# A change to a kernel

A Trainium2 kernel in Tile for eight cores. Each change is traced through the code before it is run; then its result is given, and at the end why.

## The inputs

From the reference program:

~~~python
D_MODEL = 2048
BATCH = 1
SEQ = 256
DEPTH = 1
POOL_WIDTH = D_MODEL // 2
POOL_WINDOWS = (2, 4, 8, 16)
POOL_GROUP = POOL_WIDTH // len(POOL_WINDOWS)
LRU_WIDTH = D_MODEL // 2
LRU_HEADS = 8
LRU_HEAD_DIM = LRU_WIDTH // LRU_HEADS
CONV_WIDTH = 4
LRU_C = 8.0
MIX_WIDTH = POOL_WIDTH + LRU_WIDTH
IN_PROJ_WIDTH = POOL_WIDTH + 2 * LRU_WIDTH
PEER_HEADS = 8
PEER_N_KEYS = 128
PEER_N_EXPERTS = PEER_N_KEYS * PEER_N_KEYS
PEER_D_KEY = 256
PEER_HALF = PEER_D_KEY // 2
PEER_TOPK = 16
PEER_CHUNK = 128
EPS = 1e-6
kernel_name = "hybrid_pool_rglru_peer_block"
_drawn_inputs = setup_float32
def setup_float32(seed: int = 0) -> dict:
    key = jax.random.key(0)
    ks = jax.random.split(key, 24)
    L = DEPTH
    f32 = jnp.float32
    def nrm(k, shape, scale):
        return jax.random.normal(k, shape, f32) * scale
    a0 = jax.random.uniform(ks[12], (L, LRU_WIDTH), f32, 0.9, 0.999) ** (1.0 / LRU_C)
    lru_lambda = jnp.log(a0) - jnp.log1p(-a0)
    return {
        "x": nrm(ks[0], (BATCH, SEQ, D_MODEL), 1.0),
        "norm1_g": 1.0 + nrm(ks[1], (L, D_MODEL), 0.02),
        "w_in": nrm(ks[2], (L, D_MODEL, IN_PROJ_WIDTH), D_MODEL ** -0.5),
        "pool_w": nrm(ks[3], (L, len(POOL_WINDOWS), POOL_GROUP, POOL_GROUP), POOL_GROUP ** -0.5),
        "pool_b": nrm(ks[4], (L, len(POOL_WINDOWS), POOL_GROUP), 0.01),
        "pool_scale": 1.0 + nrm(ks[5], (L, POOL_WIDTH), 0.02),
        "conv_w": nrm(ks[6], (L, CONV_WIDTH, LRU_WIDTH), CONV_WIDTH ** -0.5),
        "conv_b": nrm(ks[7], (L, LRU_WIDTH), 0.01),
        "gate_a_w": nrm(ks[8], (L, LRU_HEADS, LRU_HEAD_DIM, LRU_HEAD_DIM), LRU_HEAD_DIM ** -0.5),
        "gate_a_b": nrm(ks[9], (L, LRU_HEADS, LRU_HEAD_DIM), 0.01),
        "gate_x_w": nrm(ks[10], (L, LRU_HEADS, LRU_HEAD_DIM, LRU_HEAD_DIM), LRU_HEAD_DIM ** -0.5),
        "gate_x_b": nrm(ks[11], (L, LRU_HEADS, LRU_HEAD_DIM), 0.01),
        "lru_lambda": lru_lambda,
        "w_out": nrm(ks[13], (L, MIX_WIDTH, D_MODEL), MIX_WIDTH ** -0.5),
        "norm2_g": 1.0 + nrm(ks[14], (L, D_MODEL), 0.02),
        "peer_wq": nrm(ks[15], (L, D_MODEL, PEER_HEADS * PEER_D_KEY), D_MODEL ** -0.5),
        "peer_keys1": nrm(ks[16], (L, PEER_HEADS, PEER_N_KEYS, PEER_HALF), PEER_HALF ** -0.5),
        "peer_keys2": nrm(ks[17], (L, PEER_HEADS, PEER_N_KEYS, PEER_HALF), PEER_HALF ** -0.5),
        "peer_u": nrm(ks[18], (L, PEER_N_EXPERTS, D_MODEL), D_MODEL ** -0.5),
        "peer_v": nrm(ks[19], (L, PEER_N_EXPERTS, D_MODEL), PEER_HEADS ** -0.5),
        "norm_f_g": 1.0 + nrm(ks[20], (D_MODEL,), 0.02),
    }
def setup_float32(seed=0):
    import zlib
    import numpy as np
    out = dict(_drawn_inputs(seed))
    spreads = {}
    factors = {'pool_b': 4.14,
     'pool_scale': 2.853,
     'gate_a_b': 64.0,
     'gate_x_b': 64.0,
     'norm_f_g': 8.265,
     'conv_b': 4.642,
     'norm2_g': 4.314}
    for name, (base, spread) in spreads.items():
        noise = np.random.default_rng([zlib.crc32(name.encode()), seed]).standard_normal(out[name].shape)
        drawn = base * np.exp(spread * noise) if base else spread * noise
        out[name] = __import__('jax').numpy.asarray(drawn.astype(out[name].dtype))
    for name, factor in factors.items():
        out[name] = (out[name] * factor).astype(out[name].dtype)
    return out
def setup_inputs():
    return {k: jnp.asarray(v).astype(jnp.bfloat16) for k, v in setup_float32(0).items()}
~~~

## The kernel

This version passes the check below.

~~~python
import concourse.bass as bass
from concourse import mybir
BF = mybir.dt.bfloat16
F32 = mybir.dt.float32
U16 = mybir.dt.uint16
U32 = mybir.dt.uint32
ALU = mybir.AluOpType
ACTF = mybir.ActivationFunctionType
AX = mybir.AxisListType
RANK = ("core_a", "core_b", "hbm")
GROUPS = [list(range(8))]
EPS = 1e-6
NEG = -3.0e38
def input_shard_spec():
    return {
        "pool_w": (None, ("core_a", "core_b"), None, "hbm"),
        "pool_b": (None, ("core_a", "core_b"), "hbm"),
        "pool_scale": (None, RANK),
        "conv_w": (None, None, RANK),
        "conv_b": (None, RANK),
        "gate_a_w": (None, RANK, None, None),
        "gate_a_b": (None, RANK, None),
        "gate_x_w": (None, RANK, None, None),
        "gate_x_b": (None, RANK, None),
        "lru_lambda": (None, RANK),
        "w_out": (None, None, RANK),
        "peer_wq": (None, None, RANK),
        "peer_keys1": (None, RANK, None, None),
        "peer_keys2": (None, RANK, None, None),
        "peer_u": (None, RANK, None),
    }
def allgather(tc, out, in_, pattern, sizes=None, stream=None):
    from concourse.kernels.custom_comms import mesh
    mesh.tile_mesh_einops_device(
        tc, out, in_, repeat=pattern, sizes=sizes, replica_groups=GROUPS, stream=stream
    )
def alltoall(tc, out, in_, pattern, sizes=None, stream=None):
    from concourse.kernels.custom_comms import mesh
    mesh.tile_mesh_einops_device(
        tc, out, in_, rearrange=pattern, sizes=sizes, replica_groups=GROUPS, stream=stream
    )
def kernel(tc, ins, outs):
    nc = tc.nc
    ET = mybir.EngineType
    with (
        tc.tile_pool(name="sb", bufs=1) as sb,
        tc.tile_pool(name="ps", bufs=1, space=bass.MemoryType.PSUM) as ps,
    ):
        pid = nc.partition_id()
        with tc.manual_schedule(engines={ET.PE, ET.Activation, ET.DVE, ET.Pool, ET.SP}):
            body(tc, nc, sb, ps, pid, ins, outs)
def body(tc, nc, sb, ps, pid, ins, outs):
    V, S, T, G = nc.vector, nc.scalar, nc.tensor, nc.gpsimd
    def tile(shape, dt, name, tag=None, bufs=None):
        return sb.tile(shape, dt, name=name, tag=tag or name, bufs=bufs)
    def ps_t(shape, dt, name):
        return ps.tile(shape, dt, name=name, tag="T", bufs=2)
    def ps_m(shape, dt, name):
        return ps.tile(shape, dt, name=name, tag="M", bufs=2)
    def ps_a(shape, dt, name):
        return ps.tile(shape, dt, name=name, tag="A", bufs=4)
    def after(inst, mark):
        tc.add_manual_dep(inst, mark.name,
                          mybir.DependencyInfo(mybir.DependencyClass.Sync, mybir.DependencyReason.DATA),
                          reason="paced load")
    marks = tile([128, 4], F32, "marks")
    x_d = ins["x"][0]
    x = tile([128, 2, 2048], BF, "x", "slotX")
    for a in range(2):
        nc.sync.dma_start(out=x[:, a], in_=x_d[a * 128 : (a + 1) * 128, :])
    pr1 = tile([16, 128], BF, "pr1")
    pr2 = tile([10, 128], BF, "pr2")
    pr3 = tile([32, 128], BF, "pr3")
    S.dma_start(out=pr1[:], in_=ins["norm1_g"][0].rearrange("(k p) -> k p", p=128))
    S.dma_start(out=pr2[0:4], in_=ins["conv_w"][0])
    S.dma_start(out=pr2[4:5], in_=ins["conv_b"][:, :])
    S.dma_start(out=pr2[7:8], in_=ins["lru_lambda"][:, :])
    idf = tile([128, 128], F32, "idf")
    idb = tile([128, 128], BF, "idb")
    G.memset(idf[:], 0.0)
    G.affine_select(out=idf[:], in_=idf[:], compare_op=ALU.not_equal, fill=1.0, base=0,
                    pattern=[[-1, 128]], channel_multiplier=1)
    V.tensor_copy(out=idb[:], in_=idf[:])
    wtab = tile([128, 8], F32, "wtab")
    for g in range(4):
        G.memset(wtab[:, 2 * g : 2 * g + 2], float(2 << g))
    wcol = tile([128, 1], F32, "wcol")
    L = tile([128, 13, 256], F32, "L", "slotL")
    val, pm = L[:, 9:11], L[:, 11:13]
    tpos, P = tile([128, 17], F32, "tpos"), tile([128, 2, 256], BF, "P")
    G.iota(tpos[:], pattern=[[1, 17]], base=1, channel_multiplier=0, allow_small_or_imprecise_dtypes=True)
    G.tensor_copy(out=wcol[:], in_=wtab[:, bass.ds(pid, 1)])
    G.iota(val, pattern=[[-128, 2], [1, 256]], base=0, channel_multiplier=-1, allow_small_or_imprecise_dtypes=True)
    V.tensor_scalar(out=tpos[:], in0=tpos[:], scalar1=wcol[:], scalar2=None, op0=ALU.min)
    V.reciprocal(out=tpos[:], in_=tpos[:])
    rw = tpos[:, 16:17]
    V.tensor_scalar(out=tpos[:, 0:16], in0=tpos[:, 0:16], scalar1=wcol[:], scalar2=None, op0=ALU.mult)
    G.dma_start(out=pr2[5:6], in_=ins["gate_a_b"][0])
    G.dma_start(out=pr2[6:7], in_=ins["gate_x_b"][0])
    G.dma_start(out=pr2[8:9], in_=ins["pool_b"][0])
    G.dma_start(out=pr2[9:10], in_=ins["pool_scale"][:, :])
    wis = [tile([128, 8, 512], BF, f"wi{kh}", f"slotB{kh}") for kh in range(2)]
    wi_d = ins["w_in"][0].rearrange("(k p) c -> p k c", p=128)
    gw = tile([128, 2, 128], BF, "gw")
    pw = tile([128, 2, 128], BF, "pw")
    def load_wi(c0, c1, off):
        for kh in range(2):
            nc.sync.dma_start(out=wis[kh][:, :, c0:c1], in_=wi_d[:, kh * 8 : kh * 8 + 8, off])
    load_wi(256, 384, bass.ds(pid * 128 + 1024, 128))
    nc.sync.dma_start(out=gw[:, 0], in_=ins["gate_a_w"][0, 0])
    nc.sync.dma_start(out=gw[:, 1], in_=ins["gate_x_w"][0, 0])
    load_wi(0, 256, bass.ds((pid // 2) * 256, 256))
    nc.sync.dma_start(out=pw[:], in_=ins["pool_w"][0, 0].rearrange("(i p) j -> p i j", p=128))
    load_wi(384, 512, bass.ds(pid * 128 + 2048, 128))
    u_d = ins["peer_u"][0]
    u_st = {}
    def load_u(j, mark=None):
        jp, i = divmod(j, 2)
        if i == 0:
            tag = {3: "slotB0", 4: "slotB1"}.get(jp, "slotU")
            u_st[jp] = tile([128, 2, 2048], BF, f"u{jp}", tag, 3 if tag == "slotU" else None)
        d = nc.sync.dma_start(out=u_st[jp][:, i], in_=u_d[j * 128 : (j + 1) * 128, :])
        if mark is not None:
            after(d.ins, mark)
    load_u(0)
    load_u(1)
    wo = tile([128, 16, 256], BF, "wo", "slotO")
    nc.sync.dma_start(out=wo[:], in_=ins["w_out"][0].rearrange("(k p) c -> p k c", p=128))
    x_own = tile([128, 2, 256], BF, "x_own")
    nc.sync.dma_start(
        out=x_own[:], in_=x_d.rearrange("(a p) d -> p a d", p=128)[:, :, bass.ds(pid * 256, 256)]
    )
    nc.sync.dma_start(out=pr3[0:16], in_=ins["norm2_g"][0].rearrange("(k p) -> k p", p=128))
    nc.sync.dma_start(out=pr3[16:32], in_=ins["norm_f_g"][:].rearrange("(k p) -> k p", p=128))
    def warm(n, name):
        w = ps_m([128, 128], F32, name)
        for _ in range(n):
            T.matmul(w[:], lhsT=idb[:], rhs=idb[:], start=True, stop=True)
    pc = tile([128, 64], F32, "pc")
    g1c, g2c, gfc = pc[:, 0:16], pc[:, 32:48], pc[:, 48:64]
    cw = [pc[:, 16 + i : 17 + i] for i in range(4)]
    cb, gab, gxb, lam, pb, psc = (pc[:, 20 + i : 21 + i] for i in range(6))
    warm(18, "w0")
    p1 = ps_m([128, 16], BF, "p1")
    T.transpose(p1[:], pr1[:], idb[0:16, 0:16])
    V.tensor_copy(out=g1c, in_=p1[:])
    xg = tile([128, 16, 256], BF, "xg", "slotH", 1)
    ss = tile([128, 2], F32, "ss")
    r1 = tile([128, 2], F32, "r1")
    junk = tile([128, 2, 2048], BF, "junk", "slotO2")
    col = tile([128, 12], F32, "col")
    ab, ey, w1, lw, dd, ls = (col[:, i : i + 1] for i in range(6))
    p2 = ps_m([128, 10], BF, "p2")
    for a in range(2):
        S.activation(out=junk[:, a], in_=x[:, a], func=ACTF.Square, accum_out=ss[:, a : a + 1])
    for a in range(2):
        for h in range(2):
            tp = ps_t([128, 8, 128], BF, f"xT{a}{h}")
            for i in range(8):
                k = h * 8 + i
                T.transpose(tp[:, i], x[:, a, k * 128 : (k + 1) * 128], idb[:])
            V.tensor_tensor(out=xg[:, h * 8 : h * 8 + 8, a * 128 : (a + 1) * 128], in0=tp[:],
                            in1=g1c[:, h * 8 : h * 8 + 8].unsqueeze(2).to_broadcast([128, 8, 128]), op=ALU.mult)
    V.tensor_scalar(out=r1[:], in0=ss[:], scalar1=1.0 / 2048, scalar2=EPS, op0=ALU.mult, op1=ALU.add)
    T.transpose(p2[:], pr2[:], idb[0:10, 0:10])
    warm(4, "w1")
    nhalf = tile([128, 2], F32, "nhalf")
    G.memset(nhalf[:], -0.5)
    onesf = tile([128, 128], F32, "onesf")
    G.memset(onesf[:], 1.0)
    onesb = tile([128, 128], BF, "onesb")
    G.memset(onesb[:], 1.0)
    epsc = tile([128, 1], F32, "epsc")
    G.memset(epsc[:], EPS)
    def rstd(out, ss_ap):
        S.activation(out=out, in_=ss_ap, func=ACTF.Sqrt, scale=1.0 / 2048, bias=epsc[:])
        V.reciprocal(out=out, in_=out)
    pn = L[:, 7:9]
    G.tensor_scalar(out=pm, in0=val, scalar1=wcol[:], scalar2=rw, op0=ALU.is_lt, op1=ALU.mult)
    G.tensor_scalar(out=pn, in0=val, scalar1=0.0, scalar2=None, op0=ALU.is_ge)
    G.tensor_tensor(out=pm, in0=pm, in1=pn, op=ALU.mult)
    G.tensor_tensor(out=pm[:, 0, 0:16], in0=pm[:, 0, 0:16], in1=tpos[:, 0:16], op=ALU.mult)
    G.tensor_tensor(out=r1[:], in0=r1[:], in1=nhalf[:], op=ALU.pow)
    G.tensor_scalar(out=pn, in0=val, scalar1=0.0, scalar2=-1.0, op0=ALU.is_equal, op1=ALU.mult)
    G.tensor_tensor(out=P[:], in0=pm, in1=pn, op=ALU.add)
    V.tensor_copy(out=pc[:, 16:26], in_=p2[:])
    V.tensor_scalar(out=ab, in0=lam, scalar1=-1.0, scalar2=None, op0=ALU.mult)
    V.tensor_tensor(out=ab, in0=ab, in1=lam, op=ALU.min)
    S.activation(out=ey, in_=ab, func=ACTF.Exp)
    dgs = []
    for a in range(2):
        dg = tile([128, 128], F32, f"dg{a}")
        V.tensor_scalar(out=dg[:], in0=idf[:], scalar1=r1[:, a : a + 1], scalar2=None, op0=ALU.mult)
        dgs.append(dg)
    V.tensor_scalar(out=w1, in0=ey, scalar1=1.0, scalar2=None, op0=ALU.add)
    lru_ps = ps_a([128, 256], F32, "lru_ps")
    rb_ps = ps_m([128, 256], F32, "rb_ps")
    def lru_mm(kh):
        for k in range(kh * 8, kh * 8 + 8):
            T.matmul(lru_ps[:], lhsT=wis[kh][:, k % 8, 256:384], rhs=xg[:, k], start=k == 0, stop=k == 15)
    lru_mm(0)
    for a in range(2):
        T.matmul(rb_ps[:, a * 128 : (a + 1) * 128], lhsT=onesf[:], rhs=dgs[a][:], start=True, stop=True)
    lru_mm(1)
    rb1 = tile([128, 256], F32, "rb1")
    S.copy(out=rb1[:], in_=rb_ps[:])
    S.activation(out=lw, in_=w1, func=ACTF.Ln)
    S.activation(out=col[:, 10:11], in_=w1, func=ACTF.Tanh)
    up_ps = [ps_a([128, 256], F32, f"up_ps{a}") for a in range(2)]
    def pool_mm(kh):
        for k in range(kh * 8, kh * 8 + 8):
            for a in range(2):
                T.matmul(up_ps[a][:], lhsT=xg[:, k, a * 128 : (a + 1) * 128], rhs=wis[kh][:, k % 8, 0:256],
                         start=k == 0, stop=k == 15)
    xpad = tile([128, 3 + 256], F32, "xpad")
    V.memset(xpad[:, 0:3], 0.0)
    xc, ta, tx, aa, tn, a2, hs, gg = (L[:, i] for i in range(8))
    V.tensor_tensor(out=xpad[:, 3:], in0=lru_ps[:], in1=rb1[:], op=ALU.mult)
    V.tensor_scalar(out=xc, in0=xpad[:, 0:256], scalar1=cw[0], scalar2=cb, op0=ALU.mult, op1=ALU.add)
    for k in range(1, 4):
        V.scalar_tensor_tensor(out=xc, in0=xpad[:, k : k + 256], scalar=cw[k], in1=xc, op0=ALU.mult, op1=ALU.add)
    xcb = tile([128, 256], BF, "xcb")
    S.copy(out=xcb[:], in_=xc)
    V.tensor_scalar(out=dd, in0=w1, scalar1=-1.0, scalar2=1e-30, op0=ALU.add, op1=ALU.add)
    V.reciprocal(out=dd, in_=dd)
    V.scalar_tensor_tensor(out=lw, in0=lw, scalar=1e-30, in1=dd, op0=ALU.add, op1=ALU.mult)
    V.tensor_tensor(out=lw, in0=lw, in1=ey, op=ALU.mult)
    V.tensor_scalar(out=ls, in0=lam, scalar1=0.0, scalar2=None, op0=ALU.min)
    V.tensor_tensor(out=ls, in0=ls, in1=lw, op=ALU.subtract)
    ls4, nls4, hga, hgx = (col[:, 6 + i : 7 + i] for i in range(4))
    V.tensor_scalar(out=hga, in0=gab, scalar1=0.5, scalar2=None, op0=ALU.mult)
    V.tensor_scalar(out=hgx, in0=gxb, scalar1=0.5, scalar2=None, op0=ALU.mult)
    V.tensor_scalar(out=ls4, in0=ls, scalar1=4.0, scalar2=None, op0=ALU.mult)
    V.tensor_scalar(out=nls4, in0=ls, scalar1=-4.0, scalar2=None, op0=ALU.mult)
    pool_mm(0)
    ga_ps = ps_m([128, 256], F32, "ga_ps")
    T.matmul(ga_ps[:], lhsT=gw[:, 0], rhs=xcb[:], start=True, stop=True)
    gx_ps = ps_m([128, 256], F32, "gx_ps")
    T.matmul(gx_ps[:], lhsT=gw[:, 1], rhs=xcb[:], start=True, stop=True)
    pool_mm(1)
    S.activation(out=ta, in_=ga_ps[:], func=ACTF.Tanh, scale=0.5, bias=hga)
    S.activation(out=aa, in_=ta, func=ACTF.Exp, scale=ls4, bias=ls4)
    S.activation(out=tn, in_=ta, func=ACTF.Tanh, scale=nls4, bias=nls4)
    S.activation(out=tx, in_=gx_ps[:], func=ACTF.Tanh, scale=0.5, bias=hgx)
    V.tensor_tensor(out=a2, in0=aa, in1=aa, op=ALU.mult)
    V.scalar_tensor_tensor(out=tn, in0=a2, scalar=1.0, in1=tn, op0=ALU.add, op1=ALU.mult)
    S.activation(out=tn, in_=tn, func=ACTF.Sqrt)
    us = tile([128, 2, 256], BF, "us")
    for a in range(2):
        V.tensor_scalar(out=us[:, a], in0=up_ps[a][:], scalar1=r1[:, a : a + 1], scalar2=None, op0=ALU.mult)
    V.scalar_tensor_tensor(out=tx, in0=tx, scalar=1.0, in1=xc, op0=ALU.add, op1=ALU.mult)
    gat_ps = ps_a([128, 256], F32, "gat_ps")
    def gate_mm(kh):
        for k in range(kh * 8, kh * 8 + 8):
            T.matmul(gat_ps[:], lhsT=wis[kh][:, k % 8, 384:512], rhs=xg[:, k], start=k == 0, stop=k == 15)
    gate_mm(0)
    dps = ps_m([128, 2, 256], F32, "dps")
    for i in range(2):
        for a in range(2):
            T.matmul(dps[:, i], lhsT=us[:, a, i * 128 : (i + 1) * 128], rhs=P[:, a], start=a == 0, stop=a == 1)
    gate_mm(1)
    dT = tile([128, 2, 256], BF, "dT")
    S.copy(out=dT[:], in_=dps[:])
    S.activation(out=col[:, 10:11], in_=col[:, 10:11], func=ACTF.Gelu_apprx_tanh)
    yp_ps = ps_m([128, 256], F32, "yp_ps")
    for i in range(2):
        T.matmul(yp_ps[:], lhsT=pw[:, i], rhs=dT[:, i], start=i == 0, stop=i == 1)
    V.scalar_tensor_tensor(out=tx, in0=tx, scalar=0.5, in1=tn, op0=ALU.mult, op1=ALU.mult)
    V.tensor_tensor_scan(out=hs, data0=aa, data1=tx, initial=0.0, op0=ALU.mult, op1=ALU.add)
    V.tensor_tensor(out=gg, in0=gat_ps[:], in1=rb1[:], op=ALU.mult)
    S.activation(out=gg, in_=gg, func=ACTF.Gelu_apprx_tanh)
    yp = tile([128, 256], BF, "yp")
    V.tensor_scalar(out=yp[:], in0=yp_ps[:], scalar1=pb, scalar2=psc, op0=ALU.add, op1=ALU.mult)
    yl = tile([128, 256], BF, "yl")
    V.tensor_tensor(out=yl[:], in0=gg, in1=hs, op=ALU.mult)
    yall = tile([128, 2, 8, 256], BF, "yall", "slotX")
    allgather(tc, yall[:, 0], yp[:], "R p f -> S p R f", stream="yp")
    allgather(tc, yall[:, 1], yl[:], "R p f -> S p R f", stream="yl")
    m = G.memset(marks[:, 0:1], 0.0)
    wq = tile([128, 16, 256], BF, "wq", "slotQ")
    keys = tile([128, 2, 128], BF, "keys")
    d = nc.sync.dma_start(out=wq[:], in_=ins["peer_wq"][0].rearrange("(k p) c -> p k c", p=128))
    after(d.ins, m.ins)
    nc.sync.dma_start(out=keys[:, 0], in_=ins["peer_keys1"][0, 0])
    nc.sync.dma_start(out=keys[:, 1], in_=ins["peer_keys2"][0, 0])
    iota128 = tile([128, 128], BF, "iota128")
    G.iota(iota128[:], pattern=[[1, 128]], base=0, channel_multiplier=0, allow_small_or_imprecise_dtypes=True)
    iotaE = tile([128, 128], BF, "iotaE")
    G.iota(iotaE[:], pattern=[[8, 2], [16, 8], [1, 8]], base=0, channel_multiplier=0,
           allow_small_or_imprecise_dtypes=True)
    iotap = tile([128, 1], F32, "iotap")
    G.iota(iotap[:], pattern=[[0, 1]], base=0, channel_multiplier=1, allow_small_or_imprecise_dtypes=True)
    blk = tile([128, 128], F32, "blk")
    G.memset(blk[:], 0.0)
    G.affine_select(out=blk[:], in_=blk[:], compare_op=ALU.is_gt, fill=1.0, base=1 - 16,
                    pattern=[[-16, 8], [0, 16]], channel_multiplier=1)
    G.affine_select(out=blk[:], in_=blk[:], compare_op=ALU.is_ge, fill=0.0, base=0,
                    pattern=[[-16, 8], [0, 16]], channel_multiplier=1)
    p3 = ps_m([128, 32], BF, "p3")
    T.transpose(p3[:], pr3[:], idb[0:32, 0:32])
    V.tensor_copy(out=pc[:, 32:64], in_=p3[:])
    g2own = tile([128, 2], F32, "g2own")
    V.tensor_copy(out=g2own[:], in_=g2c[:, bass.ds(pid * 2, 2)])
    uTs = {}
    def make_uT_half(j, h, eng):
        jp, i2 = divmod(j, 2)
        if i2 == 0 and h == 0:
            uTs[jp] = tile([128, 2, 16, 128], BF, f"uT{jp}", f"slotT{jp}")
        tp = ps_t([128, 8, 128], BF, f"uTp{j}_{h}")
        for i in range(8):
            k = h * 8 + i
            T.transpose(tp[:, i], u_st[jp][:, i2, k * 128 : (k + 1) * 128], idb[:])
        dst = uTs[jp][:, i2, h * 8 : h * 8 + 8]
        if eng == "V":
            V.tensor_copy(out=dst, in_=tp[:])
        else:
            S.copy(out=dst, in_=tp[:])
    def make_uT(j, eng):
        for h in range(2):
            make_uT_half(j, h, eng[h])
    make_uT(0, "VS")
    make_uT(1, "VS")
    h_ps = [ps_a([128, 256], F32, f"h_ps{j}") for j in range(2)]
    for c in range(2):
        for j in range(2):
            for r in range(8):
                T.matmul(h_ps[j][:], lhsT=wo[:, c * 8 + r, j * 128 : (j + 1) * 128], rhs=yall[:, c, r],
                         start=c == 0 and r == 0, stop=c == 1 and r == 7)
            if c == 0:
                for a in range(2):
                    T.matmul(h_ps[j][:, a * 128 : (a + 1) * 128], lhsT=x_own[:, a, j * 128 : (j + 1) * 128],
                             rhs=idb[:], start=False, stop=False)
    hown = tile([128, 2, 256], F32, "hown")
    hpay = tile([128, 2, 256], BF, "hpay")
    for j in range(2):
        V.tensor_scalar(out=hpay[:, j], in0=h_ps[j][:], scalar1=g2own[:, j : j + 1], scalar2=None, op0=ALU.mult)
        S.copy(out=hown[:, j], in_=h_ps[j][:])
    hall = tile([128, 8, 2, 256], BF, "hall", "slotH", 1)
    allgather(tc, hall[:], hpay[:], "R p j f -> S p R j f", stream="h")
    m = G.memset(marks[:, 1:2], 0.0)
    load_u(2, m.ins)
    for j in range(3, 16):
        load_u(j)
    hres = tile([128, 8, 2, 2, 16], F32, "hres")
    def send_hres():
        alltoall(tc, hres[:], hown[:], "R p j (a S t) -> S p R j a t", sizes=dict(a=2, t=16), stream="hr")
    kT_ps = ps_m([128, 2, 128], BF, "kT_ps")
    for i in range(2):
        T.transpose(kT_ps[:, i], keys[:, i], idb[:])
    kT = tile([128, 2, 128], BF, "kT")
    V.tensor_copy(out=kT[:], in_=kT_ps[:])
    warm(24, "w2")
    qT = tile([128, 2, 256], BF, "qT")
    for i in range(2):
        q_ps = ps_a([128, 256], F32, f"q_ps{i}")
        for k in range(16):
            T.matmul(q_ps[:], lhsT=wq[:, k, i * 128 : (i + 1) * 128], rhs=hall[:, k // 2, k % 2],
                     start=k == 0, stop=k == 15)
        S.copy(out=qT[:, i], in_=q_ps[:])
    scs = []
    for a in range(2):
        s_ps = ps_a([128, 2, 128], F32, f"s_ps{a}")
        for i in range(2):
            T.matmul(s_ps[:, i], lhsT=qT[:, i, a * 128 : (a + 1) * 128], rhs=kT[:, i], start=True, stop=True)
        sc = tile([128, 2, 128], F32, f"sc{a}")
        S.copy(out=sc[:], in_=s_ps[:])
        scs.append(sc)
    SSb = tile([128, 2, 2048], BF, "SSb", "slotL")
    SS = SSb[:, 0:1].rearrange("p x (s j a t) -> p x s j a t", s=8, j=8, a=2)
    SS1 = SSb[:, 1].rearrange("p (x s j t) -> p x s j t", x=2, s=8, j=8)
    SR = tile([128, 8, 256], BF, "SR")
    SR1 = tile([128, 2, 8, 128], BF, "SR1")
    sa_ps = {}
    def stage_a(j, part=None, kh=None):
        jp, i2 = divmod(j, 2)
        n0, n1 = (0, 256) if part is None else (part * 128, part * 128 + 128)
        if i2 == 0 and kh != 1:
            sa_ps[jp, part] = ps_a([128, 2, n1 - n0], F32, f"sa{jp}_{part}")
        sa = sa_ps[jp, part][:, i2]
        for k in range(16) if kh is None else range(kh * 8, kh * 8 + 8):
            T.matmul(sa, lhsT=uTs[jp][:, i2, k], rhs=hall[:, k // 2, k % 2, n0:n1], start=k == 0, stop=k == 15)
        if kh == 0:
            return
        if part is None:
            dst = SS[:, 0, :, j].rearrange("p s a t -> p a s t")
            src = sa.rearrange("p (a s t) -> p a s t", a=2, s=8)
        else:
            dst = SS1[:, part, :, j - 8]
            src = sa.rearrange("p (s t) -> p s t", s=8)
        S.copy(out=dst, in_=src)
    def exchange_s(part=None):
        if part is None:
            alltoall(tc, SR[:], SS[:, 0].rearrange("p s j a t -> p s (j a t)"), "R p S f -> S p R f", stream="s")
        else:
            alltoall(tc, SR1[:, part], SS1[:, part].rearrange("p s j t -> p s (j t)"), "R p S f -> S p R f",
                     stream=f"s{part}")
    iota16 = iota128[:, 0:16]
    I3s = []
    def topk(a):
        sc = scs[a]
        v16 = tile([128, 2, 16], F32, f"v16{a}", "v16", 2)
        ix = tile([128, 2, 16], U16, f"ix{a}", "ix", 2)
        for i in range(2):
            tmp = tile([128, 128], F32, f"mr{a}{i}", "mr", 2)
            V.max(out=v16[:, i, 0:8], in_=sc[:, i])
            V.match_replace(out=tmp[:], in_to_replace=v16[:, i, 0:8], in_values=sc[:, i], imm_value=NEG)
            V.max(out=v16[:, i, 8:16], in_=tmp[:])
            V.max_index(out=ix[:, i, 0:8], in_max=v16[:, i, 0:8], in_values=sc[:, i])
            V.max_index(out=ix[:, i, 8:16], in_max=v16[:, i, 8:16], in_values=tmp[:])
        ixb = tile([128, 2, 16], BF, f"ixb{a}", "ixb", 2)
        V.tensor_copy(out=ixb[:], in_=ix[:])
        cand = tile([128, 16, 16], F32, f"cand{a}", "cand", 1)
        V.tensor_tensor(out=cand[:], in0=v16[:, 0].unsqueeze(2).to_broadcast([128, 16, 16]),
                        in1=v16[:, 1].unsqueeze(1).to_broadcast([128, 16, 16]), op=ALU.add)
        tv = tile([128, 16], F32, f"tv{a}", "tv", 2)
        pos = tile([128, 16], U16, f"pos{a}", "pos", 2)
        cf = cand[:].rearrange("p a b -> p (a b)")
        tmp2 = tile([128, 256], F32, f"mc{a}", "mc", 1)
        V.max(out=tv[:, 0:8], in_=cf)
        V.match_replace(out=tmp2[:], in_to_replace=tv[:, 0:8], in_values=cf, imm_value=NEG)
        V.max(out=tv[:, 8:16], in_=tmp2[:])
        V.max_index(out=pos[:, 0:8], in_max=tv[:, 0:8], in_values=cf)
        V.max_index(out=pos[:, 8:16], in_max=tv[:, 8:16], in_values=tmp2[:])
        pab = tile([128, 2, 16], U16, f"pab{a}", "pab", 2)
        V.tensor_scalar(out=pab[:, 0], in0=pos[:], scalar1=4, scalar2=None, op0=ALU.logical_shift_right)
        V.tensor_scalar(out=pab[:, 1], in0=pos[:], scalar1=15, scalar2=None, op0=ALU.bitwise_and)
        pabf = tile([128, 2, 16], BF, f"pabf{a}", "pabf", 2)
        V.tensor_copy(out=pabf[:], in_=pab[:])
        eq = tile([128, 2, 16, 16], BF, f"eq{a}", "eq", 1)
        V.tensor_tensor(out=eq[:], in0=pabf[:].unsqueeze(3).to_broadcast([128, 2, 16, 16]),
                        in1=iota16.unsqueeze(1).unsqueeze(1).to_broadcast([128, 2, 16, 16]), op=ALU.is_equal)
        V.tensor_tensor(out=eq[:], in0=eq[:], in1=ixb[:].unsqueeze(2).to_broadcast([128, 2, 16, 16]), op=ALU.mult)
        I3 = tile([128, 3, 16], F32, f"I3{a}", "I3", 2)
        V.tensor_reduce(out=I3[:, 0:2], in_=eq[:], axis=AX.X, op=ALU.add)
        V.tensor_scalar(out=I3[:, 2], in0=tv[:], scalar1=tv[:, 0:1], scalar2=None, op0=ALU.subtract)
        I3s.append(I3)
    rts = []
    idxu = tile([128, 2, 16], U32, "idxu")
    i2b = tile([128, 2, 16], BF, "i2b")
    i1b = tile([128, 2, 16], BF, "i1b")
    def send_routes(a):
        pt_ps = ps_m([16, 3, 128], F32, f"pt_ps{a}")
        for c in range(3):
            T.transpose(pt_ps[:, c], I3s[a][:, c], idf[:])
        pay = tile([16, 3, 128], F32, f"pay{a}", "pay", 2)
        S.copy(out=pay[:], in_=pt_ps[:])
        rt = tile([128, 3, 16], F32, f"rt{a}")
        alltoall(tc, rt[:], pay[:], "R k c (S t) -> S (R k) c t", sizes=dict(t=16), stream=f"rt{a}")
        rts.append(rt)
    def decode_routes(a):
        rt = rts[a]
        ti = tile([128, 16], F32, f"ti{a}")
        G.tensor_scalar(out=ti[:], in0=rt[:, 0], scalar1=128.0, scalar2=None, op0=ALU.mult)
        G.tensor_tensor(out=ti[:], in0=ti[:], in1=rt[:, 1], op=ALU.add)
        G.tensor_copy(out=idxu[:, a], in_=ti[:])
        G.tensor_copy(out=i2b[:, a], in_=rt[:, 1])
        G.tensor_copy(out=i1b[:, a], in_=rt[:, 0])
    O2 = tile([128, 32, 128], BF, "O2", "slotO2")
    i2f = i2b[:].rearrange("p a t -> p (a t)")
    def one_hots(g):
        bp = ps_m([128, 4, 128], F32, f"bp{g}")
        for i in range(4):
            t = g * 4 + i
            T.matmul(bp[:, i], lhsT=i2f[:, t : t + 1].to_broadcast([128, 128]), rhs=idb[:], start=True, stop=True)
        V.tensor_scalar(out=O2[:, g * 4 : g * 4 + 4], in0=bp[:], scalar1=iotap[:], scalar2=None, op0=ALU.is_equal)
    O1 = tile([128, 2, 16, 128], BF, "O1", "slotB0")
    def one_hots1(a):
        V.tensor_tensor(out=O1[:, a], in0=i1b[:, a].unsqueeze(2).to_broadcast([128, 16, 128]),
                        in1=iotaE[:].unsqueeze(1).to_broadcast([128, 16, 128]), op=ALU.is_equal)
    selh = tile([128, 2, 4, 8], F32, "selh")
    def extract(half, g):
        e_ps = ps_a([128, 8, 64], F32, f"e_ps{half}{g}")
        for i in range(8):
            if half == 0:
                sv = SR[:].rearrange("p c (j t) -> p (c j) t", j=8)[:, :, g * 8 + i]
            else:
                sv = SR1[:, g // 2].rearrange("p c (j t) -> p (c j) t", j=8)[:, :, (g % 2) * 8 + i]
            T.matmul(e_ps[:, i], lhsT=O2[:, g * 8 + i], rhs=sv, start=True, stop=True)
        pr = tile([128, 8, 64], F32, f"pr{half}{g}", "pr", 1)
        V.tensor_tensor(out=pr[:], in0=e_ps[:],
                        in1=O1[:, g // 2, (g % 2) * 8 : (g % 2) * 8 + 8, half * 64 : half * 64 + 64], op=ALU.mult)
        V.tensor_reduce(out=selh[:, half, g], in_=pr[:], axis=AX.X, op=ALU.add)
    v_d = ins["peer_v"][0]
    vslots = ["slotX", "slotO", "slotQ", "slotB1"]
    vslots += [f"slotT{i}" for i in range(4)] + ["slotU"] * 3 + [f"slotT{i}" for i in range(4, 8)] + ["slotX"]
    vts = []
    def gather(n):
        tag = vslots[n]
        vt = tile([128, 2, 2048], BF, f"v{n}", tag, 3 if tag == "slotU" else None)
        for i in range(2):
            a, t = divmod(n * 2 + i, 16)
            G.indirect_dma_start(out=vt[:, i], out_offset=None, in_=v_d,
                                 in_offset=bass.IndirectOffsetOnAxis(ap=idxu[:, a, t : t + 1], axis=0))
        vts.append(vt)
    rb2 = tile([128, 2, 16], F32, "rb2")
    sqh = tile([128, 16, 32], BF, "sqh")
    def norm2_squares():
        S.activation(out=sqh[:], in_=hres[:].rearrange("p r j a t -> p (r j) (a t)"), func=ACTF.Square)
    def norm2():
        n_ps = ps_m([128, 32], F32, "n_ps")
        for c in range(16):
            T.matmul(n_ps[:], lhsT=onesb[:], rhs=sqh[:, c], start=c == 0, stop=c == 15)
        rstd(rb2[:].rearrange("p a t -> p (a t)"), n_ps[:])
    gate = tile([128, 2, 16], F32, "gate")
    def softmax_exp():
        for a in range(2):
            V.tensor_tensor(out=gate[:, a], in0=rts[a][:, 2], in1=rb2[:, a], op=ALU.mult)
        S.activation(out=gate[:], in_=gate[:], func=ACTF.Exp)
    def softmax():
        z_ps = ps_m([128, 2, 16], F32, "z_ps")
        T.matmul(z_ps[:], lhsT=blk[:], rhs=gate[:], start=True, stop=True)
        rz = tile([128, 2, 16], F32, "rz")
        V.reciprocal(out=rz[:], in_=z_ps[:])
        V.tensor_tensor(out=gate[:], in0=gate[:], in1=rz[:], op=ALU.mult)
    sel = tile([128, 4, 8], F32, "sel")
    wb = tile([128, 4, 8], BF, "wb")
    wbt = wb[:].rearrange("p g t -> p (g t)")
    rb2g = rb2[:].rearrange("p a (g t) -> p (a g) t", g=2)
    gateg = gate[:].rearrange("p a (g t) -> p (a g) t", g=2)
    def weights(g):
        V.tensor_tensor(out=sel[:, g], in0=selh[:, 0, g], in1=selh[:, 1, g], op=ALU.add)
        V.tensor_tensor(out=sel[:, g], in0=sel[:, g], in1=rb2g[:, g], op=ALU.mult)
        S.activation(out=sel[:, g], in_=sel[:, g], func=ACTF.Gelu_apprx_tanh)
        V.tensor_tensor(out=wb[:, g], in0=sel[:, g], in1=gateg[:, g], op=ALU.mult)
    fins = []
    od = outs[0][0].rearrange("(a r t) (c f) -> a t c r f", a=2, r=8, f=256)
    o_pss = {}
    hresf = hres[:].rearrange("p r j a t -> p (r j) (a t)")
    def mix(g0, n, t0, t1):
        if g0 not in o_pss:
            o_pss[g0] = ps_a([128, 16, n], F32, f"o_ps{g0}")
        o_ps = o_pss[g0]
        for t in range(t0, t1):
            m, i = divmod(t, 2)
            for c in range(16):
                T.matmul(o_ps[:, c, t - g0 : t - g0 + 1], lhsT=vts[m][:, i, c * 128 : (c + 1) * 128],
                         rhs=wbt[:, t : t + 1], start=True, stop=True)
    def finish_tokens(g0, n, slot):
        y = tile([128, 16, n], F32, f"y{g0}")
        V.tensor_tensor(out=y[:], in0=o_pss[g0][:], in1=hresf[:, :, g0 : g0 + n], op=ALU.add)
        sqf = tile([128, 16, n], BF, f"sqf{g0}")
        S.activation(out=sqf[:], in_=y[:], func=ACTF.Square)
        f_ps = ps_m([128, n], F32, f"f_ps{g0}")
        for c in range(16):
            T.matmul(f_ps[:], lhsT=onesb[:], rhs=sqf[:, c], start=c == 0, stop=c == 15)
        V.tensor_tensor(out=y[:], in0=y[:], in1=gfc.unsqueeze(2).to_broadcast([128, 16, n]), op=ALU.mult)
        rf = tile([128, n], F32, f"rf{g0}")
        rstd(rf[:], f_ps[:])
        yo = tile([128, 2, n, 8], BF, f"yo{g0}")
        V.tensor_tensor(out=yo[:].rearrange("p i t c -> p c i t"), in0=y[:].rearrange("p (c i) t -> p c i t", i=2),
                        in1=rf[:].unsqueeze(1).unsqueeze(1).to_broadcast([128, 8, 2, n]), op=ALU.mult)
        yt_ps = ps_m([n * 8, 2, 128], BF, f"yt_ps{g0}")
        for i in range(2):
            T.transpose(yt_ps[:, i], yo[:, i].rearrange("p t c -> p (t c)"), idb[:])
        yt = tile([n * 8, 256], BF, f"yt{g0}")
        V.tensor_copy(out=yt[:], in_=yt_ps[:].rearrange("p i d -> p (i d)"))
        if not fins:
            fins.append(tile([128, 3, 8, 256], BF, "fins", "slotL"))
        fin = fins[0][0 : n * 8, slot]
        allgather(tc, fin, yt[:], "R p f -> S p R f", stream=f"f{slot}")
        a, t0 = divmod(g0, 16)
        nc.sync.dma_start(out=od[a, t0 : t0 + n].rearrange("t c r f -> (t c) r f"), in_=fin)
    def step(j, lead, eng="SS", part=None):
        for kh in range(2):
            if lead is not None:
                make_uT_half(lead, kh, eng[kh])
            stage_a(j, part, kh)
    topk(0)
    topk(1)
    make_uT(2, "SS")
    step(0, 3)
    step(1, 4)
    send_routes(0)
    decode_routes(0)
    send_hres()
    step(2, 5)
    step(3, 6)
    for n in range(3):
        gather(n)
    step(4, 7)
    send_routes(1)
    gather(3)
    decode_routes(1)
    one_hots1(0)
    step(5, 8)
    one_hots(0)
    one_hots(1)
    step(6, 9)
    one_hots(2)
    one_hots(3)
    one_hots1(1)
    step(7, 10)
    exchange_s()
    for n in range(4, 8):
        gather(n)
    norm2_squares()
    step(8, 11, "SS", 0)
    one_hots(4)
    step(9, 12, "SS", 0)
    one_hots(5)
    norm2()
    softmax_exp()
    step(10, 13, "SS", 0)
    one_hots(6)
    step(11, 14, "SS", 0)
    extract(0, 0)
    one_hots(7)
    softmax()
    step(12, 15, "SS", 0)
    extract(0, 1)
    step(13, None, "SS", 0)
    extract(0, 2)
    step(14, None, "SS", 0)
    extract(0, 3)
    step(15, None, "SS", 0)
    exchange_s(0)
    for n in range(8, 11):
        gather(n)
    for j in range(8, 16):
        step(j, None, None, 1)
        if j == 13:
            extract(1, 0)
        if j == 14:
            extract(1, 1)
    weights(0)
    weights(1)
    exchange_s(1)
    gather(11)
    gather(12)
    mix(0, 16, 0, 2)
    gather(13)
    gather(14)
    gather(15)
    mix(0, 16, 2, 10)
    extract(1, 2)
    extract(1, 3)
    weights(2)
    weights(3)
    mix(0, 16, 10, 16)
    mix(16, 8, 16, 18)
    finish_tokens(0, 16, 0)
    mix(16, 8, 18, 24)
    mix(24, 8, 24, 26)
    finish_tokens(16, 8, 1)
    mix(24, 8, 26, 32)
    finish_tokens(24, 8, 2)
~~~

## The check

Each version is built for the chip and then run in the instruction-level simulator with its race detector on. The run must end, and the outputs must be finite and agree with the reference within bounds. A version can fail by a data race, a semaphore race, a deadlock, NaN or inf, wrong values, a read of memory that it has not written, or a refusal by the build. The simulator fills memory that was never written with NaN and refuses most reads of bytes that still belong to an earlier tile. Tile gives a tile its slot at its first write; tiles of one tag take their slots in the order in which the code first writes them, while other ready work may be reordered; a deadlock over slots is found when the kernel is built.

## Change 1, to the kernel above

~~~diff
--- before.py
+++ after.py
@@ -132,6 +132,7 @@
     )
     nc.sync.dma_start(out=pr3[0:16], in_=ins["norm2_g"][0].rearrange("(k p) -> k p", p=128))
     nc.sync.dma_start(out=pr3[16:32], in_=ins["norm_f_g"][:].rearrange("(k p) -> k p", p=128))
+    load_u(2)
     def warm(n, name):
         w = ps_m([128, 128], F32, name)
         for _ in range(n):
@@ -283,6 +284,7 @@
     after(d.ins, m.ins)
     nc.sync.dma_start(out=keys[:, 0], in_=ins["peer_keys1"][0, 0])
     nc.sync.dma_start(out=keys[:, 1], in_=ins["peer_keys2"][0, 0])
+    load_u(3)
     iota128 = tile([128, 128], BF, "iota128")
     G.iota(iota128[:], pattern=[[1, 128]], base=0, channel_multiplier=0, allow_small_or_imprecise_dtypes=True)
     iotaE = tile([128, 128], BF, "iotaE")
@@ -338,8 +340,8 @@
     hall = tile([128, 8, 2, 256], BF, "hall", "slotH", 1)
     allgather(tc, hall[:], hpay[:], "R p j f -> S p R j f", stream="h")
     m = G.memset(marks[:, 1:2], 0.0)
-    load_u(2, m.ins)
-    for j in range(3, 16):
+    load_u(4, m.ins)
+    for j in range(5, 16):
         load_u(j)
     hres = tile([128, 8, 2, 2, 16], F32, "hres")
     def send_hres():
@@ -349,7 +351,8 @@
         T.transpose(kT_ps[:, i], keys[:, i], idb[:])
     kT = tile([128, 2, 128], BF, "kT")
     V.tensor_copy(out=kT[:], in_=kT_ps[:])
-    warm(24, "w2")
+    make_uT(2, "VS")
+    make_uT(3, "VS")
     qT = tile([128, 2, 256], BF, "qT")
     for i in range(2):
         q_ps = ps_a([128, 256], F32, f"q_ps{i}")
@@ -374,9 +377,9 @@
     def stage_a(j, part=None, kh=None):
         jp, i2 = divmod(j, 2)
         n0, n1 = (0, 256) if part is None else (part * 128, part * 128 + 128)
-        if i2 == 0 and kh != 1:
-            sa_ps[jp, part] = ps_a([128, 2, n1 - n0], F32, f"sa{jp}_{part}")
-        sa = sa_ps[jp, part][:, i2]
+        if kh != 1:
+            sa_ps[j] = ps_a([128, n1 - n0], F32, f"sa{j}_{part}")
+        sa = sa_ps[j][:]
         for k in range(16) if kh is None else range(kh * 8, kh * 8 + 8):
             T.matmul(sa, lhsT=uTs[jp][:, i2, k], rhs=hall[:, k // 2, k % 2, n0:n1], start=k == 0, stop=k == 15)
         if kh == 0:
@@ -535,29 +538,40 @@
             for c in range(16):
                 T.matmul(o_ps[:, c, t - g0 : t - g0 + 1], lhsT=vts[m][:, i, c * 128 : (c + 1) * 128],
                          rhs=wbt[:, t : t + 1], start=True, stop=True)
-    def finish_tokens(g0, n, slot):
+    fst = {}
+    def finish_a(g0, n):
         y = tile([128, 16, n], F32, f"y{g0}")
         V.tensor_tensor(out=y[:], in0=o_pss[g0][:], in1=hresf[:, :, g0 : g0 + n], op=ALU.add)
-        sqf = tile([128, 16, n], BF, f"sqf{g0}")
+        sqf = tile([128, 16, n], F32, f"sqf{g0}")
         S.activation(out=sqf[:], in_=y[:], func=ACTF.Square)
-        f_ps = ps_m([128, n], F32, f"f_ps{g0}")
-        for c in range(16):
-            T.matmul(f_ps[:], lhsT=onesb[:], rhs=sqf[:, c], start=c == 0, stop=c == 15)
-        V.tensor_tensor(out=y[:], in0=y[:], in1=gfc.unsqueeze(2).to_broadcast([128, 16, n]), op=ALU.mult)
-        rf = tile([128, n], F32, f"rf{g0}")
-        rstd(rf[:], f_ps[:])
         yo = tile([128, 2, n, 8], BF, f"yo{g0}")
         V.tensor_tensor(out=yo[:].rearrange("p i t c -> p c i t"), in0=y[:].rearrange("p (c i) t -> p c i t", i=2),
-                        in1=rf[:].unsqueeze(1).unsqueeze(1).to_broadcast([128, 8, 2, n]), op=ALU.mult)
+                        in1=gfc.rearrange("p (c i) -> p c i", i=2).unsqueeze(3).to_broadcast([128, 8, 2, n]),
+                        op=ALU.mult)
+        sr = tile([128, n], F32, f"sr{g0}")
+        V.tensor_reduce(out=sr[:], in_=sqf[:].rearrange("p c t -> p t c"), axis=AX.X, op=ALU.add)
+        s8 = tile([128, n, 8], F32, f"s8{g0}")
+        V.tensor_copy(out=s8[:], in_=sr[:].unsqueeze(2).to_broadcast([128, n, 8]))
+        fst[g0] = (s8, yo)
+    def finish_b(g0, n):
+        s8, yo = fst[g0]
         yt_ps = ps_m([n * 8, 2, 128], BF, f"yt_ps{g0}")
         for i in range(2):
             T.transpose(yt_ps[:, i], yo[:, i].rearrange("p t c -> p (t c)"), idb[:])
+        f_ps = ps_m([n * 8, 1], F32, f"f_ps{g0}")
+        T.matmul(f_ps[:], lhsT=s8[:].rearrange("p t c -> p (t c)"), rhs=onesf[:, 0:1], start=True, stop=True)
+        rf = tile([128, 1], F32, f"rf{g0}")
+        S.activation(out=rf[0 : n * 8], in_=f_ps[:], func=ACTF.Sqrt, scale=1.0 / 2048, bias=epsc[0 : n * 8])
+        V.reciprocal(out=rf[0 : n * 8], in_=rf[0 : n * 8])
         yt = tile([n * 8, 256], BF, f"yt{g0}")
-        V.tensor_copy(out=yt[:], in_=yt_ps[:].rearrange("p i d -> p (i d)"))
+        V.tensor_scalar(out=yt[:], in0=yt_ps[:].rearrange("p i d -> p (i d)"), scalar1=rf[0 : n * 8], scalar2=None,
+                        op0=ALU.mult)
+        fst[g0] = yt
+    def finish_c(g0, n, slot):
         if not fins:
             fins.append(tile([128, 3, 8, 256], BF, "fins", "slotL"))
         fin = fins[0][0 : n * 8, slot]
-        allgather(tc, fin, yt[:], "R p f -> S p R f", stream=f"f{slot}")
+        allgather(tc, fin, fst[g0][:], "R p f -> S p R f", stream=f"f{slot}")
         a, t0 = divmod(g0, 16)
         nc.sync.dma_start(out=od[a, t0 : t0 + n].rearrange("t c r f -> (t c) r f"), in_=fin)
     def step(j, lead, eng="SS", part=None):
@@ -567,63 +581,63 @@
             stage_a(j, part, kh)
     topk(0)
     topk(1)
-    make_uT(2, "SS")
-    step(0, 3)
-    step(1, 4)
+    step(0, 4)
+    step(1, 5)
     send_routes(0)
     decode_routes(0)
     send_hres()
-    step(2, 5)
-    step(3, 6)
+    step(2, 6)
+    step(3, 7)
     for n in range(3):
         gather(n)
-    step(4, 7)
     send_routes(1)
+    step(4, 8)
     gather(3)
     decode_routes(1)
     one_hots1(0)
-    step(5, 8)
+    step(5, 9)
     one_hots(0)
     one_hots(1)
-    step(6, 9)
+    step(6, 10)
     one_hots(2)
     one_hots(3)
     one_hots1(1)
-    step(7, 10)
+    step(7, 11)
     exchange_s()
     for n in range(4, 8):
         gather(n)
+    step(8, 12, "SS", 0)
+    one_hots(4)
+    step(9, 13, "SS", 0)
+    one_hots(5)
+    step(10, 14, "SS", 0)
+    one_hots(6)
+    step(11, 15, "SS", 0)
     norm2_squares()
-    step(8, 11, "SS", 0)
-    one_hots(4)
-    step(9, 12, "SS", 0)
-    one_hots(5)
+    extract(0, 0)
+    one_hots(7)
+    step(12, None, "SS", 0)
     norm2()
     softmax_exp()
-    step(10, 13, "SS", 0)
-    one_hots(6)
-    step(11, 14, "SS", 0)
-    extract(0, 0)
-    one_hots(7)
-    softmax()
-    step(12, 15, "SS", 0)
     extract(0, 1)
     step(13, None, "SS", 0)
     extract(0, 2)
     step(14, None, "SS", 0)
+    softmax()
     extract(0, 3)
     step(15, None, "SS", 0)
     exchange_s(0)
+    S.activation(out=col[:, 10:11], in_=col[:, 10:11], func=ACTF.Gelu_apprx_tanh)
     for n in range(8, 11):
         gather(n)
     for j in range(8, 16):
         step(j, None, None, 1)
-        if j == 13:
+        if j == 11:
             extract(1, 0)
-        if j == 14:
+        if j == 12:
             extract(1, 1)
-    weights(0)
-    weights(1)
+            weights(0)
+            weights(1)
     exchange_s(1)
     gather(11)
     gather(12)
@@ -631,16 +645,23 @@
     gather(13)
     gather(14)
     gather(15)
-    mix(0, 16, 2, 10)
+    mix(0, 16, 2, 7)
     extract(1, 2)
     extract(1, 3)
     weights(2)
     weights(3)
-    mix(0, 16, 10, 16)
-    mix(16, 8, 16, 18)
-    finish_tokens(0, 16, 0)
-    mix(16, 8, 18, 24)
-    mix(24, 8, 24, 26)
-    finish_tokens(16, 8, 1)
-    mix(24, 8, 26, 32)
-    finish_tokens(24, 8, 2)
+    S.activation(out=col[:, 11:12], in_=epsc[:], func=ACTF.Sqrt)
+    mix(0, 16, 7, 16)
+    finish_a(0, 16)
+    mix(16, 8, 16, 20)
+    finish_b(0, 16)
+    finish_c(0, 16, 0)
+    mix(16, 8, 20, 24)
+    finish_a(16, 8)
+    mix(24, 8, 24, 28)
+    finish_b(16, 8)
+    finish_c(16, 8, 1)
+    mix(24, 8, 28, 32)
+    finish_a(24, 8)
+    finish_b(24, 8)
+    finish_c(24, 8, 2)
~~~

### Trace

1. Hunks in order.
 - Early `load_u(2)`: tile `u1`, tag `slotU`, SP queue.
 - `load_u(3)` after the key loads: second half of `u1`.
 - The marked load becomes `load_u(4, m.ins)`, and the loop starts at 5.
 - `warm(24, "w2")` becomes `make_uT(2)` and `make_uT(3)`: PSUM tag T, `slotT1`.
 - `stage_a`: one A bank per `j` instead of per pair; the key loses `part`.
 - `finish_tokens` splits into a/b/c: `sqf` becomes F32, `sr` and `s8` are new, `rf` is [128,1], and the norm moves after the transpose.
 - Schedule: leads are j+4; `send_routes(1)`, `norm2`, `softmax`, `extract` and `weights` move; two table-warming activations write `col` columns 10 and 11; the mix ranges change.

2. Loads. `slotU` has 3 slots. First writes come in the order u0, u1, u2 (j=4), then u5, u6, u7, then v8 to v10. u5 waits for `make_uT(0)` and `make_uT(1)`, both earlier. u6 waits for j=2,3, now made before `qT`. u7 waits for j=4,5, in steps 0 and 1. u3 (`slotB0`) and u4 (`slotB1`) wait for `gate_mm`. Only `load_u(4)` waits on the mark after the `h` gather, and its first reader is `step(0, 4)`. No cycle arises.

3. Leads. Steps 0 to 11 make j=4 to 15, and 0 to 3 are made earlier, so `stage_a(j)` always finds `uTs[j // 2]` written. Is `gather(3)` on `slotB1` caught? u4 is last read by the lead 9 in `step(5, 9)`, emitted after the gather. GpSimd stalls there with `decode_routes(1)` behind it. What TensorE, ScalarE and VectorE need before lead 9 is `decode_routes(0)`'s output for `one_hots1(0)`, already ahead on the GpSimd queue. `one_hots(0..3)` read t 0 to 15, all of a=0. `one_hots1(1)` comes after step 6. The stall resolves. O1 in `slotB0` needs leads 6 and 7, which are steps 2 and 3: before it.

4. `stage_a`. With kh=0 a bank is made, `if kh != 1`; kh=1 uses the same `sa_ps[j]` with no other j between them. Part 1 at j=8 overwrites the dictionary entry, after part 0's copy was emitted. Sizes are 1024 or 512 bytes in one bank. k=0 starts and k=15 stops, one group per bank. The four A slots rotate, each freed by `S.copy`. The views `p (a s t)` and `p (s t)` match 256 and 128 columns.

5. Extracts. `extract(0,0)` needs O2 groups 0 and 1; (0,1) needs 2 and 3; (0,2) needs 4 and 5; (0,3) needs 6 and 7. `one_hots(7)` stands before (0,1). `extract(1,0)` at j=11 reads `SR1[:, 0]` from `exchange_s(0)`, issued before the loop on every core; the exchange does not depend on that loop. `weights(0)` needs `rb2`, `gate` and both `selh` halves, all emitted before. `softmax_exp` follows `norm2`, and `softmax` follows both.

6. Mix. Ranges 0–2, 2–7, 7–16, 16–20, 20–24, 24–28 and 28–32 cover every token once. t 2 to 6 read `wb` group 0, and t 7 to 15 read groups 0 and 1; both are written. v15 takes `slotX` after v0, whose reads t=0,1 come before `gather(15)`. Three `o_ps` tiles and the extract tiles fit four A slots, because each extract bank is freed by its multiply.

7. Finish arithmetic. `sr[p,t]` sums 16 squares in F32. `s8` repeats it over 8 columns, so the matmul with `onesf[:, 0:1]` yields the token total on row t*8+c, which is the row order of `yo`'s `p t c`. Scaling by 1/2048, sqrt and reciprocal give the rstd; `yt` multiplies the transposed y·g by it. This is the former result, rounded at one other place. The BF transpose has unit steps and even runs, so every pair fills an aligned word, as the Trainium skill's PSUM page asks. `V.tensor_scalar` has one PSUM tensor input and an SBUF pointer scalar. `rf[0 : n*8]` is written before its read.

8. `col` is [128,12]; indices 6 to 9 hold the gate constants, 10 is the warming cell and 11 is free. `epsc` is set long before. The reread of column 10 is finite.

9. Space. The topk scratch has single buffers, so is the partition nearly full? Tags with their largest tile: `slotX`, B0, B1, O, Q, H and O2 at 8192 each = 57344; `slotU` 24576; `slotT0..7` 65536; `slotL` 13312 (13·256·4). Sum 160768.

10. Small tiles, each rounded to 32 bytes per partition.
 - marks to `pw` (with `idf`, `idb`, `tpos` 96, `P`): 3776; through `dg1`: 7040.
 - `rb1` 1024, `xpad` 1056, `xcb` 512, `us` 1024, `dT` 1024, `yp` and `yl` 1024: 12704.
 - keys 512, two iotas 512, `iotap` 32, `blk` 512, `g2own` 32: 14304.
 - `hown` 2048, `hpay` 1024, `hres` 2048, `kT` 512, `qT` 1024, two `sc` 2048: 23008.
 - `SR` and `SR1` 8192: 31200.
 - topk: v16 256, ix 128, mr 1024, ixb 128, cand 1024, tv 128, pos 64, mc 1024, pab 128, pabf 128, eq 1024, I3 384 = 5440.
 - routes: idxu 128, i2b and i1b 128, pay 3072, rt 384, ti 128 = 3840.
 - `selh` 256, `pr` 2048, `rb2` 128, `sqh` 1024, `gate` 128, `rz` 128, `sel` 128, `wb` 64 = 3904.
 Sum 44384.

11. Finish tiles. Before: y 2048, sqf 1024, yo 1024, rf 128, yt 1536 = 5760, a total of 210912. After: y 2048, sqf 2048, yo 1024, sr 128, s8 1024, rf 96, yt 1536 = 7904, a total of 213056.

12. The Trainium skill's SBUF page gives 224 KiB active less 16 KiB of descriptor scratch, about 208 KiB: 212992 bytes. The earlier kernel leaves 2080 bytes, consistent with its passing. The new one needs 2144 more and exceeds the limit by 64. Without the 32-byte rounding the total would be 344 lower and would fit, but the pool pads each tile so. Each of these tiles has its own tag, so none shares a slot with a dead one.

13. Weighing. Order, slots, indices and arithmetic close. The space sum does not: `s8`, `sr` and the F32 `sqf` push the pool 64 bytes over, met at allocation before any run. The excess is small and the skill's limit is approximate, so a pass stays quite possible; in that case the riskiest access is `gather(3)` on `slotB1`, closed by `step(5, 9)`. The forecast is a build refusal for lack of SBUF.

Verdict before the run: the build refuses it (chance of passing: 42 in 100).

### Result

The version was refused by the build.

~~~text
ValueError: Not enough space for pool "sb" with 208.0625 kb per partition, max_allocated=0 in MemoryType.SB. There was 207.8740234375 kb per partition left
Pool allocated at kernel.py:58
~~~

## Trying a fix

Steps 9 to 12 found it: the message's 208.0625 kb is step 11's 213056 bytes. The 207.8740234375 kb left is 212863 bytes, so the excess is 193. At least 193 bytes must go; the dead `sqf` tiles can share one slot, keeping F32.

~~~diff
--- before.py
+++ after.py
@@ -543,5 +543,5 @@
         y = tile([128, 16, n], F32, f"y{g0}")
         V.tensor_tensor(out=y[:], in0=o_pss[g0][:], in1=hresf[:, :, g0 : g0 + n], op=ALU.add)
-        sqf = tile([128, 16, n], F32, f"sqf{g0}")
+        sqf = tile([128, 16, n], F32, f"sqf{g0}", "sqf", 1)
         S.activation(out=sqf[:], in_=y[:], func=ACTF.Square)
         yo = tile([128, 2, n, 8], BF, f"yo{g0}")
~~~

One slot of 1024 bytes replaces 1024 + 512 + 512, so the pool needs 212032 bytes and leaves 831. The new dependency is of each later `Square` on the earlier `V.tensor_reduce`, which `finish_a` emits before that `Square`'s `y` on VectorE and which needs nothing later, so no slot cycle arises. The remaining risk is a fault that the refusal hid, in the moved extracts or the new norm. That risk is moderate; a pass is expected. Chance of passing: 85 in 100.

The patched version passed the check.

The run confirms that the pool now fits and that the moved extracts and the new norm pass; no hunk was tested alone, and the patched version was not run on a chip. The patch cures the fault and keeps `sqf` F32. It gives up no overlap of a later `Square` with the earlier group's `tensor_reduce`, since VectorE writes that `Square`'s `y` after that `tensor_reduce`. Sharing one tag among the `y` tiles, dead after `yo`, would also free 1024 bytes.

## Why change 1 failed

The deciding rule is that the padded slots of all tags in a pool must fit the bytes left, whether or not their tiles are alive together. It comes from the build's message; the SBUF page gives only about 208 KiB. With `bufs=1`, a tile given no tag takes its name as its tag and, when no other tile in the pool has that tag, keeps its own bytes. Before the change, 1951 bytes of slack protected these lines.

On a chip. The build refuses this version, so no program exists and nothing reaches a chip.

The trace in hindsight. The forecast was right, for the right cause. Steps 9 to 11 decided it, and their sum holds.

Step 12 is false on the limit: "212992 bytes" is 212863 by the message, 129 less than the page's approximate figure. So "leaves 2080 bytes" is 1951, and "exceeds the limit by 64" is 193. Step 13 repeats "64 bytes over". Step 9's "The topk scratch has single buffers" is false: only `cand`, `mc` and `eq` do, and step 10 counts the rest double. Step 7's "rounded at one other place" is also false: `sqf` loses its BF rounding, and the output is now rounded to BF twice, in `yo` before the norm and in `yt` after it.

The result settles the doubt over the approximate limit and confirms the 32-byte rounding; without its 344 bytes the pool would have fitted. The patched version passed with the new order of gathers, extracts and leads.

To carry over. When a change to a nearly full pool adds tiles with their own tags, enlarges the largest tile of a tag (as from BF to F32) or raises a tag's buffer count, add up every tag in bytes with its padding and buffer count. Take the SBUF page's figure of about 208 KiB as an upper estimate: the message left slightly less.
